# A change to a kernel

A Trainium2 kernel in raw Bass. Each change is traced through the code before it is run; then its result is given, and at the end why.

## The inputs

From the reference program:

~~~python
D_MODEL = 1024
BATCH = 1
SEQ = 512
DEPTH = 1
N_HEADS_A = D_MODEL // 128
HEAD_DIM_A = 64
A_QK_WIDTH = N_HEADS_A * 2 * HEAD_DIM_A
A_V_WIDTH = N_HEADS_A * 2 * HEAD_DIM_A
N_HEADS_B = D_MODEL // 128
DK_B = 128
DV_B = 128
B_QK_WIDTH = N_HEADS_B * DK_B
B_V_WIDTH = N_HEADS_B * DV_B
CONV_B = 4
CHUNK_B = 64
N_BRANCH = 2
D_FF = ((8 * D_MODEL // 3 + 127) // 128) * 128
CONV_FF = 3
D_PLE = 256
N_BUCKETS = 32
MAX_DISTANCE = 128
Q_BLOCK = 128
EPS = 1e-6
NEG_INF = -1e30
SPLITS = (A_QK_WIDTH, A_QK_WIDTH, A_V_WIDTH, B_QK_WIDTH, B_QK_WIDTH, B_V_WIDTH, B_V_WIDTH, N_HEADS_B, N_HEADS_B, N_BRANCH * D_MODEL)
D_IN = sum(SPLITS)
kernel_name = "hybrid_diffattn_gdn_convffn_block"
_drawn_inputs = setup_inputs
def setup_inputs(seed: int = 0) -> dict:
    key = jax.random.key(seed)
    ks = jax.random.split(key, 26)
    f32 = jnp.float32
    nrm = lambda k, shape, s: jax.random.normal(k, shape, f32) * s
    gain = lambda k, shape: 1.0 + 0.02 * jax.random.normal(k, shape, f32)
    dt = jnp.exp(jax.random.uniform(ks[10], (DEPTH, N_HEADS_B), f32, math.log(1e-3), math.log(1e-1)))
    return {
        "x": nrm(ks[0], (BATCH, SEQ, D_MODEL), 1.0),
        "p": nrm(ks[1], (DEPTH, BATCH, SEQ, D_PLE), 1.0),
        "w_in": nrm(ks[2], (DEPTH, D_MODEL, D_IN), D_MODEL ** -0.5),
        "attn_norm": gain(ks[3], (DEPTH, D_MODEL)),
        "qnorm_a": gain(ks[4], (DEPTH, HEAD_DIM_A)),
        "knorm_a": gain(ks[5], (DEPTH, HEAD_DIM_A)),
        "lam_a": nrm(ks[6], (DEPTH, 4, HEAD_DIM_A), 0.1),
        "subln_a": gain(ks[7], (DEPTH, 2 * HEAD_DIM_A)),
        "rel_bias": nrm(ks[8], (N_BUCKETS, N_HEADS_A), 0.3),
        "conv_b": nrm(ks[9], (DEPTH, CONV_B, 2 * B_QK_WIDTH + B_V_WIDTH), CONV_B ** -0.5),
        "a_log_b": jnp.log(jax.random.uniform(ks[11], (DEPTH, N_HEADS_B), f32, 1.0, 16.0)),
        "dt_bias_b": dt + jnp.log(-jnp.expm1(-dt)),
        "onorm_b": gain(ks[12], (DEPTH, DV_B)),
        "w_br_a": nrm(ks[13], (DEPTH, A_V_WIDTH, D_MODEL), A_V_WIDTH ** -0.5),
        "w_br_b": nrm(ks[14], (DEPTH, B_V_WIDTH, D_MODEL), B_V_WIDTH ** -0.5),
        "w_out": nrm(ks[15], (DEPTH, D_MODEL, D_MODEL), D_MODEL ** -0.5),
        "ffn_norm": gain(ks[16], (DEPTH, D_MODEL)),
        "w_up": nrm(ks[17], (DEPTH, D_MODEL, 2 * D_FF), D_MODEL ** -0.5),
        "conv_ff": nrm(ks[18], (DEPTH, CONV_FF, 2 * D_FF), CONV_FF ** -0.5),
        "conv_ff_bias": nrm(ks[19], (DEPTH, 2 * D_FF), 0.01),
        "w_down": nrm(ks[20], (DEPTH, D_FF, D_MODEL), D_FF ** -0.5),
        "ple_norm": gain(ks[21], (DEPTH, D_MODEL)),
        "w_ple_gate": nrm(ks[22], (DEPTH, D_MODEL, D_MODEL), D_MODEL ** -0.5),
        "w_ple_proj": nrm(ks[23], (DEPTH, D_PLE, D_MODEL), D_PLE ** -0.5),
    }
def setup_inputs(seed=0):
    import zlib
    import numpy as np
    out = dict(_drawn_inputs(seed))
    spreads = {}
    factors = {'attn_norm': 3.555,
     'qnorm_a': 7.974,
     'knorm_a': 6.906,
     'subln_a': 52.531,
     'onorm_b': 42.52,
     'ffn_norm': 12.279,
     'conv_ff_bias': 24.311,
     'ple_norm': 200.0,
     'rel_bias': 4.738,
     'p': 8.0,
     'w_ple_gate': 8.0,
     'w_ple_proj': 8.0}
    for name, (base, spread) in spreads.items():
        noise = np.random.default_rng([zlib.crc32(name.encode()), seed]).standard_normal(out[name].shape)
        drawn = base * np.exp(spread * noise) if base else spread * noise
        out[name] = __import__('jax').numpy.asarray(drawn.astype(out[name].dtype))
    for name, factor in factors.items():
        out[name] = (out[name] * factor).astype(out[name].dtype)
    return out
~~~

## The kernel

This version passes the check below. Parts that the changes do not touch are left out, as marked.

~~~python
import math
from contextlib import ExitStack
import numpy as np
import concourse.bass as bass
from concourse import mybir
F32 = mybir.dt.float32
F32R = mybir.dt.float32r
ALU = mybir.AluOpType
ACT = mybir.ActivationFunctionType
AX_X = mybir.AxisListType.X
P = 128
T = 512
NT = T // P
D = 1024
KD = D // P
H = 8
HEAD = 64
# ... lines 18 to 24 stand in the diff
KF = FF // P
PLE = 256
KP = PLE // P
PIECE = 2
EPS = 1e-6
NEG = -1e30
LAM_INIT = 0.8 - 0.6 * math.exp(0.0)
COLS = {"qa": 0, "ka": D, "va": 2 * D, "qb": 3 * D, "kb": 4 * D, "vb": 5 * D, "zb": 6 * D,
        "ba": 7 * D, "g0": 7 * D + 16, "g1": 8 * D + 16}
C_ID, C_FLIP, C_CUM, C_HALF, C_ONES, C_MASK, C_HOT = 0, 1, 2, 3, 4, 5, 6
# ... lines 35 to 39 left out
def constants():
# ... lines 41 to 47 left out
    put(C_HALF, j // HEAD == i // HEAD)
# ... lines 49 to 64 left out
        self.bank = bank
# ... lines 66 to 75 left out
    def at(self, n, turn=0):
        turn, n = turn + n // len(self.slots), n % len(self.slots)
        s, b = self.slots[n], self.banks[n]
        return Chunk(turn * len(self.slots) + (self.first + n), s,
                     turn * self.slots.count(s) + (self.slot0.get(s, 0) + self.slots[:n].count(s) + 1),
                     b, turn * self.banks.count(b) + (self.bank0.get(b, 0) + self.banks[:n].count(b)))
FIRST = ("qa", "ka", "va")
TURN = ("qb", "vb", "qa", "ka", "va", "zb")
LATE = ("qb", "vb", "zb")
KEY_BANKS = (5, 6, 7)
HEAD_BANKS = (1, 0, 2)
AHEAD = {"qa": 2, "ka": 2, "va": 2, "qb": 1, "vb": 1, "zb": 1}
class Stream:
    def __init__(self):
        self.count, self.slot, self.bank = 0, {}, {3: 1}
# ... lines 91 to 115 left out
def build(nc, x, p, w_in, attn_norm, qnorm_a, knorm_a, lam_a, subln_a, rel_bias, conv_b, a_log_b,
# ... lines 117 to 120 left out
    with ctx:
# ... lines 122 to 124 left out
        def sem(name):
            if name not in sems:
                sems[name] = ctx.enter_context(nc.semaphore(name))
            return sems[name]
# ... lines 129 to 139 left out
        LOW, UP = slice(0, HEAD), slice(HEAD, P)
        def strip(b):
            return slice(SUB * b, SUB * (b + 1))
# ... lines 143 to 178 left out
        dd = sb("dd", [P, ROWS, HEAD], F32, lead)
        xs = sb("xs", [P, SUB, SUB], F32, lead)
        li = sb("li", [P, SUB, SUB], F32, lead)
        prod = sb("prod", [P, 256], F32, lead)
        lt6 = sb("lt6", [P, ROWS, HEAD], F32, lead)
        lead.close()
        lead = ExitStack()
        sb("dd_again", [P, ROWS, HEAD], F32, lead)
# ... lines 187 to 194 left out
        qeg, at_ = (sb(n, [P, NT, P], F32, lead) for n in ("qeg", "at_"))
# ... lines 196 to 202 left out
        vbt = sb("vbt", [P, NT, P], F32, ws)
        dec, crow = (sb(n, [P, NT, P], F32, ws) for n in ("dec", "crow"))
        qb, vb = (sb(n, [P, T], F32, ws) for n in ("qb", "vb"))
# ... lines 206 to 209 left out
        eg, kT = (sb(n, [P, NT, P], F32, ws) for n in ("eg", "kT"))
        ksum, kln, kroot, kz, kzb = (sb(n, [P, ROWS], F32, ws) for n in ("ksum", "kln", "kroot", "kz", "kzb"))
        ast = sb("ast", [P, 16], F32, ws)
        decs, crows = (dec, dec2), (crow, crow2)
        us = vbt
# ... lines 215 to 235 left out
        bank = [ctx.enter_context(nc.psum_tensor(f"bank{b}", [P, T], F32)) for b in range(8)]
        def tiles(b):
            return bank[b][:, :].rearrange("p (t c) -> p t c", c=P)
        def groups(b, width):
            return bank[b][:, :].rearrange("p (n c) -> p n c", c=width)
        xf = o_a[:, 1:H + 1, :].rearrange("p h (t c) -> p (h t) c", c=P)
# ... lines 242 to 270 left out
        def halves_ob(h):
            return h < H - 2
# ... lines 273 to 279 left out
        def _(sp):
            def load(c, w, col0, k=KD, row0=0):
# ... lines 282 to 285 left out
                elif c.number > 3:
# ... lines 287 to 315 left out
            def rows_of(h):
                if h == 0:
                    sp.wait_ge(sem("key_rows_read"), H - 1)
                else:
                    sp.wait_ge(sem("rows_read"), h)
                    sp.wait_ge(sem("eg"), h)
# ... lines 322 to 385 left out
        def _(pool):
            def split(c, k=KD):
                pool.wait_ge(high_ready, c.number + 1)
                for k0 in range(0, k, PIECE):
                    ks = slice(k0, min(k0 + PIECE, k))
# ... lines 391 to 409 left out
            for h in range(H - 2):
                for n in range(len(TURN)):
                    both(stream.heads[h].at(n))
                    if h == 0 and n == 0:
                        pool.wait_ge(sem("turned_back"), 2)
                        pool.wait_ge(low_ready, stream.heads[0].at(0).number + 1)
                        for b in range(2):
                            pool.tensor_copy(xf[strip(b), :, strip(b)], li[strip(b), :, :]).then_inc(sem("xf_set"), 1)
# ... lines 418 to 436 left out
        def _(pe):
# ... lines 438 to 464 left out
                def step(self, n=1):
                    for _ in range(n):
                        while self.gens:
                            try:
                                next(self.gens[0])
                                break
                            except StopIteration:
                                self.gens.pop(0)
# ... lines 473 to 522 left out
            def key_products(h):
# ... lines 524 to 527 left out
                elif h < 3:
# ... lines 529 to 531 left out
                for t in range(NT):
                    s = slice(t * P, (t + 1) * P)
                    mm = pe.matmul(tiles(b)[:, t, :], key(h)[:, s], key(h)[:, s], start=True, stop=True)
# ... lines 535 to 560 left out
            def scores(h, i):
# ... lines 562 to 566 left out
                for j in range(2):
                    s = slice(64 * j, 64 * j + 64)
# ... lines 569 to 583 left out
            def k_turn(h):
                pe.wait_ge(sem("k_silu"), h + 1)
                if h > 0:
                    pe.wait_ge(sem("turned_read"), h)
                else:
                    pe.wait_ge(sem("lower"), H)
                for t in range(NT):
                    mm = pe.transpose(tiles(6)[:, t, :], key(h)[:, t * P:(t + 1) * P], ident)
                mm.then_inc(sem("kb_T"), 1)
            def ob_sum(h):
                if halves_ob(h):
# ... lines 595 to 611 left out
            def pair_low(g):
                b = (5, 7)[g]
                pe.wait_ge(sem("turned_back"), 1)
                for n in range(HALF):
                    m = g * HALF + n
                    at = slice(n * SUB, (n + 1) * SUB)
                    pe.matmul(bank[b][strip(1), at], dd[strip(0), m, SUB:2 * SUB], dd[strip(0), m, 0:SUB],
                              start=True, stop=True)
                    mm = pe.matmul(bank[b][strip(3), at], dd[strip(2), m, SUB:2 * SUB], dd[strip(2), m, 0:SUB],
                                   start=True, stop=True)
                mm.then_inc(sem("inverse_u"), 1)
            def pair_high(g):
                b = (5, 7)[g]
                pe.wait_ge(sem("turned_back"), 2)
                pe.wait_ge(sem("inverse_ui"), g + 1)
                for n in range(HALF):
                    m = g * HALF + n
                    at = slice(n * SUB, (n + 1) * SUB)
                    pe.matmul(bank[b][strip(0), at], dd[strip(1), m, 0:SUB], li[strip(1), m, :],
                              start=True, stop=True)
# ... lines 632 to 660 stand in the diff
                f.step(1)
                scores(0, 1)
                f.step(8)
                turn_w(0, 1)
                f.step(1)
                scores(0, 2)
                f.step(8)
                turn_w(0, 2)
                f.step(1)
                scores(0, 3)
# ... lines 671 to 682 left out
            def turn(h, at, fill, attention=True, more_a=True, steps=STEPS):
                a = h + 1
                f = Fill(*fill)
                before, scan = steps
                if attention:
# ... lines 688 to 690 left out
                f.step(before[0])
                pe.wait_ge(sem("q_silu"), h + 1)
                if h > 0:
                    pe.wait_ge(sem("ob_scaled"), h)
                    pe.wait_ge(sem("ob_sq"), h)
                else:
                    pe.wait_ge(sem("k_copied"), 1)
                for t in range(NT):
                    s = slice(t * P, (t + 1) * P)
                    mm = pe.matmul(tiles(6)[:, t, :], key(h)[:, s], qb[:, s], start=True, stop=True)
# ... lines 701 to 713 stand in the diff
                if attention:
                    scores(a, 1)
                pe.wait_ge(sem("vb_ready"), h + 1)
                pe.wait_ge(sem("qk_read"), h + 1)
                for t in range(NT):
# ... lines 719 to 729 stand in the diff
                    turn_w(a, 1)
                f.step(before[4])
# ... lines 732 to 748 stand in the diff
                pe.wait_ge(sem("xf_set"), 3)
                pe.wait_ge(sem("turned_read"), h + 1)
                pe.matmul(tiles(7)[:, 0, :], xf[:, h * NT, :], vbt[:, 0, :], start=True, stop=True).then_inc(sem("v_mm"), 1)
                if attention:
                    turn_w(a, 3)
                    v_turn(a)
                for t in range(NT):
                    ts = slice(t * P, (t + 1) * P)
                    if t > 0:
                        pe.wait_ge(sem("state"), h * 3 + t)
                        pe.matmul(tiles(7)[:, t, :], key(h)[:, ts], state[:, :], start=True, stop=True).then_inc(sem("ks"), 1)
                        pe.matmul(bank[6][:, ts], state[:, :], qeg[:, t, :], start=True, stop=False, skip_group_check=True)
                        f.step(scan[t][2])
                        pe.wait_ge(sem("v_rest"), h * 3 + t)
                        pe.matmul(tiles(7)[:, t, :], xf[:, h * NT + t, :], vbt[:, t, :], start=True, stop=True).then_inc(sem("v_mm"), 1)
# ... lines 764 to 769 left out
                    if t == 0 and attention:
                        pe.wait_ge(sem("k_copied"), a + 1)
                    mm = pe.matmul(bank[6][:, ts], us[:, t, :], at_[:, t, :], start=(t == 0), stop=True, skip_group_check=True)
# ... lines 773 to 775 left out
                    if t == 0 and attention:
                        attend(a)
                    if attention and t == (1 if halves_oa(a) else 2):
# ... lines 779 to 781 left out
                if attention:
# ... lines 783 to 789 left out
            for h in range(H - 2):
                turn(h, place(stream.heads[h], TURN), fill_of(stream.heads[h], TURN), steps=STEPS if h > 0 else STEPS_FIRST)
            turn(H - 2, place(stream.late, LATE), fill_of(stream.late, LATE) + [gemm(stream.mix_a.at(q, 0), hn_hi, hn_lo) for q in range(2)],
                 more_a=False, steps=STEPS_LATE)
# ... lines 794 to 800 left out
            f = turn(H - 1, None, fill, attention=False, more_a=False, steps=STEPS_LAST)
# ... lines 802 to 822 left out
            for n in range(KD):
                if n >= 2:
                    pe.wait_ge(sem("x1_ready"), n - 1)
                for t in range(NT):
                    mm = pe.transpose(tiles(5 + n % 2)[:, t, :], x_back[:, t, n * P:(n + 1) * P], ident)
# ... lines 828 to 834 left out
            for name, part in FFN_ORDER:
                first_k, k = 8 * FFN_HALF[part], FFN_PARTS[part]
                if name == "up":
# ... lines 838 to 844 left out
                    if part == 0:
                        pe.wait_ge(sem("p_in"), 16)
                        for c in range(KP):
                            for t in range(NT):
                                mm = pe.transpose(tiles(5 + c)[:, t, :], p_tok[:, t, c * P:(c + 1) * P], ident)
# ... lines 850 to 856 left out
            def turn_y(c, q):
                pe.wait_ge(sem("yT"), c + 2)
                for t in range(NT):
                    mm = pe.transpose(tiles(5)[:, t, :], yT[q][:, t * P:(t + 1) * P], ident)
# ... lines 861 to 876 left out
        def _(act):
            act.sem_inc(sem("a_exp"), 1)
            def done(ins, name, value):
                ins.then_inc(sem(name) if isinstance(name, str) else name, 1)
                act.wait_ge(sem(name) if isinstance(name, str) else name, value)
# ... lines 882 to 888 left out
            def high(c):
# ... lines 890 to 955 left out
            def softmax(h, i):
                w = (i + 1) * P
                act.wait_ge(sem("a_nmax"), h * 4 + (i + 1))
                act.wait_ge(sem("a_turned"), h * 4 + i + 1)
                for j in range(2):
                    done(nc.scalar.activation(pr[j][:, 0:w], bank[3 + j][:, 0:w], ACT.Exp,
                                              bias=ast[:, 2 + j:3 + j], scale=-1.0, accum_out=ast[:, 4 + j:5 + j]),
                         "a_exp", h * 8 + (2 * i + j + 1) + 1)
            def keep_w(h, i):
                act.wait_ge(sem("a_turned"), h * 4 + (i + 1) + 1)
                done(nc.scalar.activation(wT[:, 0:i + 1, i * P:(i + 1) * P], tiles(3)[:, 0:i + 1, :], ACT.Copy),
                     "a_wT", h * 4 + (i + 1))
# ... lines 968 to 970 left out
            def first_tap(h, n, c):
                act.wait_ge(product_ready, c.number + 1)
                if h > 0:
                    if n == 0:
                        act.wait_ge(sem("qk"), h)
                        act.wait_ge(sem("qeg"), h)
                    if n == 2:
                        act.wait_ge(sem("vb_T"), h)
                done(nc.scalar.activation((qb, key(h), vb)[n][:, :], bank[c.bank][:, :], ACT.Copy,
                                          scale=col(PA_CONV + 72 + 8 * n, h)), *stage("tap", h, n))
            def silu_exp(h, n):
                s = silu[h % 2 if n == 1 else 0][:, :]
                wait(act, *stage("b_conv", h, n))
                if n == 1 and h > 1:
                    act.wait_ge(sem("k_silu"), h - 1)
                if n == 0:
                    if h > 0:
                        act.wait_ge(sem("vb_ready"), h)
                    else:
                        act.wait_ge(sem("k_silu"), H)
                if n == 2:
                    act.wait_ge(sem("q_silu"), h + 1)
                link(nc.scalar.activation(s, (qb, key(h), vb)[n][:, :], ACT.Exp, scale=-1.0))
                sigmoid(s, *stage("b_sigmoid", h, n))
# ... lines 995 to 1004 left out
            def square_q(h):
# ... lines 1006 to 1008 left out
                link(nc.scalar.activation(sqb[h % 2][:, :], qb[:, :], ACT.Square))
            def k_copy(h):
# ... lines 1011 to 1013 left out
                done(nc.scalar.activation(kT[:, :, :], tiles(6), ACT.Copy), "k_copied", h + 1)
            def key_norms():
                act.wait_ge(sem("k_sums"), 1)
                link(nc.scalar.activation(kln[:, :], ksum[:, :], ACT.Ln, bias=sm[:, 28:29]))
                link(nc.scalar.activation(kroot[:, :], kln[:, :], ACT.Exp, scale=0.5))
# ... lines 1019 to 1027 left out
            def head_exps(h):
                act.wait_ge(sem("rows_in"), 16 * (h + 1))
                if h > 0:
                    act.wait_ge(sem("qeg"), h)
                nc.scalar.activation(egl[:, h % 2, :, :], crow[:, :, P - 1:P], ACT.Exp)
                done(nc.scalar.activation(eg[:, :, :], crow[:, :, :], ACT.Exp), "eg", h + 1)
            def decay_exp(h):
                act.wait_ge(sem("rows_read"), h + 1)
                done(nc.scalar.activation(dec[:, :, :], dec[:, :, :], ACT.Exp), "dec", h + 1)
# ... lines 1037 to 1045 left out
            def diagonals(h):
                m = slice(h * NT, (h + 1) * NT)
# ... lines 1048 to 1050 left out
            def place_rows():
                act.wait_ge(sem("xf_set"), 1)
                act.wait_ge(sem("turned_back"), 1)
                for b in (1, 0):
                    done(nc.scalar.activation(xf[strip(b), :, HEAD + SUB * b:HEAD + SUB * (b + 1)], dd[strip(b), :, 0:SUB], ACT.Copy),
                         "placed", 2 - b)
            def pair_sign(g):
                b, m = (5, 7)[g], slice(g * ROWS // 2, (g + 1) * ROWS // 2)
                act.wait_ge(sem("inverse_x"), g + 1)
                nc.scalar.activation(xf[strip(0), m, SUB:2 * SUB], groups(b, SUB)[strip(0), :, :], ACT.Copy, scale=-1.0)
                done(nc.scalar.activation(xf[strip(2), m, 3 * SUB:P], groups(b, SUB)[strip(2), :, :], ACT.Copy, scale=-1.0),
                     "placed", 3 + g)
            def place_columns():
                act.wait_ge(sem("turned_back"), 2)
                for b in (2, 3):
                    done(nc.scalar.activation(xf[strip(b), :, strip(b)], li[strip(b), :, :], ACT.Copy), "placed", b + 3)
            def half_take(g):
                b = (5, 7)[g % 2]
                act.wait_ge(sem("inverse_x"), g + 3)
                done(nc.scalar.activation(xf[LOW, 8 * g:8 * g + 8, UP], groups(b, HEAD)[LOW, :, :], ACT.Copy, scale=-1.0),
                     "xf_ready", g + 1)
            def first_decay():
                act.wait_ge(sem("rows_in"), 16)
                for t in range(NT):
                    ins = nc.scalar.activation(dec[:, t, :], crow[:, t, :], ACT.Relu,
                                               bias=gates[:, G_CUM, t, 0:1], scale=-1.0)
                done(ins, "rows_read", 1)
                done(nc.scalar.activation(dec[:, :, :], dec[:, :, :], ACT.Exp, scale=-1.0), "dec", 1)
# ... lines 1079 to 1086 left out
            def pair_copy(g):
                b = (5, 7)[g]
                act.wait_ge(sem("inverse_u"), g + 1)
                m = slice(g * ROWS // 2, (g + 1) * ROWS // 2)
                nc.scalar.activation(dd[strip(1), m, 0:SUB], groups(b, SUB)[strip(1), :, :], ACT.Copy)
                done(nc.scalar.activation(dd[strip(3), m, 0:SUB], groups(b, SUB)[strip(3), :, :], ACT.Copy), "inverse_ui", g + 1)
            def half_copy(g):
                b = (5, 7)[g % 2]
                act.wait_ge(sem("inverse_u"), g + 3)
                done(nc.scalar.activation(lt6[UP, 8 * g:8 * g + 8, :], groups(b, HEAD)[UP, :, :], ACT.Copy), "inverse_ui", g + 3)
            def lead_turn(at):
                softmax(0, 0)
                keep_w(0, 0)
                first_tap(0, 0, at("qb"))
                softmax(0, 1)
                keep_w(0, 1)
                first_tap(0, 2, at("vb"))
                head_exps(0)
                softmax(0, 2)
                silu_exp(0, 0)
                keep_w(0, 2)
                k_copy(0)
                prep_qk(1, 0, at("qa"))
                softmax(0, 3)
                silu_exp(0, 2)
                keep_w(0, 3)
                v_copy(0)
                prep_r(1, 0, at("qa"))
                first_decay()
                attention_square(0)
                prep_qk(1, 1, at("ka"))
                square_q(0)
# ... lines 1119 to 1125 stand in the diff
                    done(nc.scalar.activation(oa_hi[:, k, :], o_a[:, k, :], ACT.Copy), "o_high", k + 1)
            def turn(h, at, gate_at, attention=True, more_a=True):
                a = h + 1
                if not attention:
                    high_a(range(H - 1, H))
                if attention:
# ... lines 1132 to 1140 stand in the diff
                if attention:
# ... lines 1142 to 1166 stand in the diff
                    if more_a:
                        prep_r(h + 2, 0, at("qa"))
                    if not more_a:
                        high_a(range(2))
                    attention_square(a)
                    if more_a:
                        prep_qk(h + 2, 1, at("ka"))
                    decay_exp(a)
                    if not more_a:
# ... lines 1176 to 1190 left out
                if halves_ob(h):
                    ob_high(h)
                if not attention:
# ... lines 1194 to 1206 left out
            for h in range(H):
# ... lines 1208 to 1212 left out
                silu_exp(h, 1)
# ... lines 1214 to 1232 left out
            turn(H - 1, None, places[H - 1], attention=False, more_a=False)
            ob_r(H - 1)
            def mix(seg, n, made, used, ahead, own=2):
                for q in range(2):
# ... lines 1237 to 1241 left out
                    if q < own:
                        high(seg.at(q + 3, n))
                if own == 0:
                    act.wait_ge(low_ready, seg.at(5, n).number)
                for q in range(2, 4):
                    high(seg.at(q + 3, n))
# ... lines 1248 to 1265 left out
            for n in range(KD):
                split_x1(0, n, PA_FFN)
                high(stream.out.at(n + 3))
# ... lines 1269 to 1274 left out
            for name, part in FFN_ORDER:
                if name == "up":
                    seg = stream.up[part]
                    for pair in range(FFN_PARTS[part]):
                        f = FFN_FIRST[part] + pair
                        for q, u, v in ((0, u0, vr0), (1, u1, vr1)):
                            high(seg.at(2 * pair + q + 3))
# ... lines 1282 to 1293 left out
                elif part < 2:
                    with act.Fori(0, stream.down[part].turns) as n:
                        for q in range(4):
                            high(stream.down[part].at(q + 3, n))
                else:
                    for n in range(KD):
                        high(stream.down[part].at(n + 3))
# ... lines 1301 to 1303 left out
            def ple_turn(n, ahead):
                for q in range(4):
                    if q < ahead:
                        high(stream.ple.at(q + 3, n))
# ... lines 1308 to 1315 left out
        def _(dve):
# ... lines 1317 to 1321 left out
            def done(ins, name, value):
                ins.then_inc(sem(name) if isinstance(name, str) else name, 1)
                dve.wait_ge(sem(name) if isinstance(name, str) else name, value)
# ... lines 1325 to 1385 left out
            done(V.tensor_tensor(gt(G_A), turned[:, :, H:2 * H],
                                 dtb[:, :].unsqueeze(1).to_broadcast([P, NT, H]), ALU.add), "ba_gates", 3)
# ... lines 1388 to 1391 left out
            done(V.scalar_tensor_tensor(out=gt(G_G), in0=gt(G_U), scalar=-1.0,
                                        in1=alexp.unsqueeze(1).to_broadcast([P, NT, H]), op0=ALU.mult, op1=ALU.mult),
# ... lines 1394 to 1398 left out
            def prep(h, n):
                dve.wait_ge(sem("a_r"), h * 2 + (n + 1))
                dve.wait_ge(sem("a_scores"), h * 4 + 1)
                done(V.scalar_tensor_tensor(out=(qa, ka)[n][:, :], in0=(qa_raw, ka_raw)[n][:, :],
                                            scalar=(gq8, pt[:, PA_KN:PA_KN + 1])[n], in1=sqr[n][:, :],
                                            op0=ALU.mult, op1=ALU.mult), "qka_ready", h * 2 + (n + 1) + 1)
# ... lines 1405 to 1415 left out
            def low_ob(h):
                dve.wait_ge(sem("o_sq_high"), count_ob(h))
                done(V.tensor_tensor(ob_low[:, :], sqo[:, :], o_high[:, :].bitcast(F32), ALU.subtract),
                     "o_sq_low", count_ob(h))
            def maxima(h, i):
                w, near = (i + 1) * P, min(i + 1, 2) * P
                dve.wait_ge(sem("a_scores"), h * 4 + (i + 1) + 1)
                for j in range(2):
                    b = bank[3 + j]
                    ins = V.tensor_tensor(b[:, w - near:w], b[:, w - near:w], bias_of(h, near), ALU.subtract)
                link(ins)
                dve.wait_ge(sem("a_exp"), h * 8 + 2 * i + 1)
                for j in range(2):
                    ins = V.tensor_reduce(ast[:, 2 + j:3 + j], bank[3 + j][:, 0:w], AX_X, ALU.min)
                done(ins, "a_nmax", h * 4 + (i + 1))
            def bias_of(h, near):
                return bias[:, bass.ds(h, 1), 256 - near:256].rearrange("p a b -> p (a b)")
            def combine(h, i):
                w = (i + 1) * P
                dve.wait_ge(sem("a_exp"), h * 8 + (2 * i + 2) + 1)
                link(V.reciprocal(ast[:, 6:8], ast[:, 4:6]))
                link(V.tensor_scalar(pr[1][:, 0:w], pr[1][:, 0:w], ast[:, 7:8], nlam, ALU.mult, ALU.mult))
                done(V.scalar_tensor_tensor(out=pr[0][:, 0:w], in0=pr[0][:, 0:w], scalar=ast[:, 6:7],
                                            in1=pr[1][:, 0:w], op0=ALU.mult, op1=ALU.add), "a_w", h * 4 + (i + 1))
            def conv(h, n, c):
                y, src = (qb, key(h), vb)[n], bank[c.bank]
                def tap(j):
                    return col(PA_CONV + 24 * j + 8 * n, h)
                def middle(j):
                    back = 3 - j
                    if j == 2:
                        wait(dve, *stage("tap", h, n))
                    link(V.scalar_tensor_tensor(out=y[:, back:], in0=src[:, 0:T - back], scalar=tap(j),
                                                in1=y[:, back:], op0=ALU.mult, op1=ALU.add))
                def end():
                    done(V.scalar_tensor_tensor(out=y[:, 3:], in0=src[:, 0:T - 3], scalar=tap(0),
                                                in1=y[:, 3:], op0=ALU.mult, op1=ALU.add), bank_free[c.bank], c.uses + 1)
                    dve.sem_inc(sem(stage("b_conv", h, n)[0]), 1)
                return [lambda: middle(2), lambda: middle(1), end]
            def finish_silu(h, n):
                y = (qb, key(h), vb)[n]
                def end():
                    wait(dve, *stage("b_sigmoid", h, n))
                    s = silu[h % 2 if n == 1 else 0]
                    done(V.tensor_tensor(y[:, :], y[:, :], s[:, :], ALU.mult),
                         ("q_silu", "k_silu", "vb_ready")[n], h + 1)
                return [end]
            def steps(*lists):
                for some in lists:
                    for step in some:
                        step()
            def flat(t):
                return t[:, :, :].rearrange("p t c -> p (t c)")
# ... lines 1469 to 1474 left out
            def decay(h):
                dve.wait_ge(sem("rows_in"), 16 * (h + 1))
                decay_rows(h, dec, crow, "rows_read")
            def lower(h):
                b, d, m = KEY_BANKS[h % 3], decs[h % 2], slice(h * NT, (h + 1) * NT)
                dve.wait_ge(sem("kk"), h + 1)
                dve.wait_ge(sem("key_dec"), h + 1)
                V.tensor_tensor(lt6[LOW, m, :], tiles(b)[LOW, :, UP], d[LOW, :, UP], ALU.mult)
                V.tensor_tensor(dd[LOW, m, :], tiles(b)[LOW, :, LOW], d[LOW, :, LOW], ALU.mult)
                done(V.tensor_tensor(dd[UP, m, :], tiles(b)[UP, :, UP], d[UP, :, UP], ALU.mult), "lower", h + 1)
            def wide(t):
                return t[:, :, :].rearrange("p i j -> p (i j)")
            def gather():
                dve.wait_ge(sem("diagonals"), H)
                link(V.transpose(li[:, :, :], dd[:, :, 0:SUB].rearrange("p n i -> p i n")))
                done(V.transpose(ksum[:, :], wide(li)[:, 0:SUB * SUB:SUB + 1]), "k_sums", 1)
                link(V.memset(xs[:, :, :], 0.0))
            def scale_rows():
                dve.wait_ge(sem("k_root"), 1)
                link(V.tensor_tensor(kz[:, :].rearrange("p (h t) -> p h t", t=NT), kz[:, :].rearrange("p (h t) -> p h t", t=NT),
# ... lines 1495 to 1500 stand in the diff
                    n, w = SUB - 1 - j, j + 1
                    part = prod[:, 0:n * w].rearrange("p (i c) -> p i c", c=w)
                    link(V.tensor_tensor(part, li[:, w:SUB, j:w].to_broadcast([P, n, w]),
                                         xs[:, j:w, 0:w].to_broadcast([P, n, w]), ALU.mult))
                    link(V.tensor_tensor(xs[:, w:SUB, 0:w], xs[:, w:SUB, 0:w], part, ALU.subtract))
            def turn_back():
# ... lines 1507 to 1512 stand in the diff
                dve.wait_ge(sem("placed"), 3 + g)
                done(V.transpose(xf[strip(1), m, HEAD:HEAD + SUB], xf[strip(0), m, SUB:2 * SUB]), "pairs", g + 1)
            def first_mask():
                dve.wait_ge(sem("dec"), 1)
                link(V.tensor_tensor(dec[:, :, :], dec[:, :, :], cum.unsqueeze(1).to_broadcast([P, NT, P]), ALU.mult))
            def finish_ob(h):
                dve.wait_ge(sem("ob_r"), h + 1)
                done(V.tensor_tensor(dyn(o_b, h), dyn(o_b, h), sqo[:, :], ALU.mult), "ob_done", h + 2)
            def attention_scale(h):
                dve.wait_ge(sem("oa_r"), h + 1)
                done(V.scalar_tensor_tensor(out=dyn(o_a, h),
# ... lines 1524 to 1557 stand in the diff
                     "kb_read", h + 1)
            def turn(h, at, attention=True, more_a=True):
# ... lines 1560 to 1580 stand in the diff
                    low_a(range(7, H))
                dve.wait_ge(sem("vb_T"), h + 1)
                done(V.tensor_tensor(vbt[:, :, :], tiles(6), kroot[:, h * NT:(h + 1) * NT].unsqueeze(2).to_broadcast([P, NT, P]),
                                     ALU.mult), "turned_read", h + 1)
# ... lines 1585 to 1597 stand in the diff
                        low_qk(h + 2, 0)
                    combine(a, 3)
                    finish_z(h)
                else:
                    finish_ob(h - 1)
                    finish_z(h)
                side = []
                if attention:
                    side = finish_silu(a, 2)
                    if not more_a:
                        side += [lambda k=k: low_a((k,)) for k in range(NT - 1)]
                else:
                    side = [lambda: None] + [lambda q=q: mix_a(q, stream.mix_a.at(2 + q), sqr[q]) for q in range(2)]
                if more_a:
                    side += [lambda: low_oa(a), lambda: low_qk(h + 2, 1), lambda: prep(h + 2, 0)]
                dve.wait_ge(sem("v_mm"), h * NT + 1)
                done(V.tensor_copy(us[:, 0, :], tiles(7)[:, 0, :]), "vnew", h * NT + 1)
                for t in range(NT):
                    if t > 0:
                        dve.wait_ge(sem("ks"), h * 3 + t)
                        done(V.scalar_tensor_tensor(out=vbt[:, t, :], in0=tiles(7)[:, t, :],
                                                    scalar=gates[:, G_EXP, t, h:h + 1], in1=vbt[:, t, :],
                                                    op0=ALU.mult, op1=ALU.subtract), "v_rest", h * 3 + t)
                        dve.wait_ge(sem("v_mm"), h * NT + t + 1)
                        done(V.tensor_scalar(us[:, t, :], tiles(7)[:, t, :], -1.0, None, ALU.mult), "vnew", h * NT + t + 1)
                    if side:
                        side.pop(0)()
                    if t < NT - 1:
                        dve.wait_ge(sem("kv"), h * 3 + (t + 1))
                        if t == 0:
                            done(V.tensor_copy(state[:, :], bank[5][:, 0:P]), "state", h * 3 + 1)
                            if attention:
# ... lines 1630 to 1634 left out
                if attention:
                    attention_scale(a)
                if more_a:
                    prep(h + 2, 1)
# ... lines 1639 to 1643 left out
                if attention and not more_a:
                    low_a(range(NT - 1, 5))
# ... lines 1646 to 1648 left out
            def low_a(chunks):
                dve.wait_ge(sem("a_out"), H)
                for k in chunks:
                    dve.wait_ge(sem("o_high"), k + 1)
                    done(V.tensor_tensor(oa_lo[:, k, :], o_a[:, k, :], oa_hi[:, k, :].bitcast(F32), ALU.subtract),
                         "o_split", k + 1)
# ... lines 1655 to 1663 left out
            for h in range(H):
                steps(conv(h, 1, stream.keys.at(h)))
# ... lines 1666 to 1670 left out
                steps(finish_silu(h, 1))
            lower(H - 2)
            lower(H - 1)
            prep(0, 0)
# ... lines 1675 to 1681 left out
            turn(H - 1, None, attention=False, more_a=False)
            finish_ob(H - 1)
# ... lines 1684 to 1706 left out
            def low(stage, c, gain):
# ... lines 1708 to 1716 left out
            def behind(stage, k, gain):
                if k > 0:
                    low(stage, k - 1, gain)
# ... lines 1720 to 1732 left out
            low(0, KD - 1, PA_FFN)
# ... lines 1734 to 1761 left out
            for name, part in FFN_ORDER:
# ... lines 1763 to 1773 left out
                else:
# ... lines 1775 to 1784 left out
                    else:
# ... lines 1786 to 1792 left out
                        low(1, KD - 1, PA_PLE)
# ... lines 1794 to 1806 left out
            def turned_y(k):
                dve.wait_ge(sem("y_T"), k + 1)
                done(V.tensor_scalar(y_tok[:, :, bass.ds(k * P, P)], tiles(5), 1.0, None, ALU.mult), "y_ready", k + 1)
# ... lines 1810 to 1833 left out
~~~

## The check

Each version is built for the chip and then run in the instruction-level simulator with its race detector on. The run must end, and the outputs must be finite and agree with the reference within bounds. A version can fail by a data race, a semaphore race, a deadlock, NaN or inf, wrong values, a read of memory that it has not written, or a refusal by the build. The simulator fills memory that was never written with NaN and refuses most reads of bytes that still belong to an earlier tile.

## Change 1, to the kernel above

~~~diff
--- before.py
+++ after.py
@@ -18,7 +18,7 @@
 SUB = 32
 ROWS = 4 * H
 STEPS = ((2, 3, 1, 8, 1, 8, 1, 9), ((1, 1), (1, 1, 1), (1, 1, 1), (1, 1, 1)))
-STEPS_FIRST = ((2, 4, 1, 9, 1, 8, 1, 8), ((1, 1), (1, 1, 1), (1, 1, 1), (1, 1, 1)))
+STEPS_FIRST = ((2, 4, 1, 8, 1, 8, 1, 9), ((1, 1), (1, 1, 1), (1, 1, 1), (1, 1, 1)))
 STEPS_LATE = ((2, 3, 1, 7, 1, 8, 1, 8), ((0, 0), (1, 1, 1), (1, 1, 1), (1, 1, 1)))
 STEPS_LAST = ((2, 3, 2, 7, 1, 5, 1, 3), ((1, 1), (2, 2, 2), (2, 2, 2), (2, 2, 2)))
 FF = 2816
@@ -632,29 +632,33 @@
                     mm = pe.matmul(bank[b][strip(2), at], dd[strip(3), m, 0:SUB], li[strip(3), m, :],
                                    start=True, stop=True)
                 mm.then_inc(sem("inverse_x"), 1)
-            def half_low(g):
-                b = (5, 7)[g % 2]
-                pe.wait_ge(sem("placed"), 2)
-                pe.wait_ge(sem("pairs"), 1 if g < 2 else 2)
+            def low_half(m):
+                b = (5, 7)[m // 8 % 2]
+                at = slice(m % 8 * HEAD, (m % 8 + 1) * HEAD)
+                return pe.matmul(bank[b][UP, at], lt6[LOW, m, :], xf[LOW, m, UP], start=True, stop=True)
+            def high_half(m):
+                b = (5, 7)[m // 8 % 2]
+                at = slice(m % 8 * HEAD, (m % 8 + 1) * HEAD)
+                return pe.matmul(bank[b][LOW, at], lt6[UP, m, :], xf[UP, m, UP], start=True, stop=True)
+            def halves(g):
+                pe.wait_ge(sem("placed"), 2 if g < 0 else 6)
+                pe.wait_ge(sem("pairs"), 1 if g < 1 else 2)
+                if g >= 0:
+                    pe.wait_ge(sem("inverse_ui"), g + 3)
                 if g > 0:
                     pe.wait_ge(sem("ob_sum_read"), g)
                 for n in range(8):
-                    m = g * 8 + n
-                    mm = pe.matmul(bank[b][UP, n * HEAD:(n + 1) * HEAD], lt6[LOW, m, :], xf[LOW, m, UP],
-                                   start=True, stop=True)
-                mm.then_inc(sem("inverse_u"), 1)
-            def half_high(g):
-                b = (5, 7)[g % 2]
-                pe.wait_ge(sem("placed"), 6)
-                pe.wait_ge(sem("inverse_ui"), g + 3)
-                for n in range(8):
-                    m = g * 8 + n
-                    mm = pe.matmul(bank[b][LOW, n * HEAD:(n + 1) * HEAD], lt6[UP, m, :], xf[UP, m, UP],
-                                   start=True, stop=True)
-                mm.then_inc(sem("inverse_x"), 1)
+                    if g < H // 2 - 1:
+                        low = low_half(8 * g + 8 + n)
+                    if g >= 0:
+                        high = high_half(8 * g + n)
+                if g < H // 2 - 1:
+                    low.then_inc(sem("inverse_u"), 1)
+                if g >= 0:
+                    high.then_inc(sem("inverse_x"), 1)
             def lead_turn(at, fill):
                 f = Fill(*fill)
-                f.step(1)
+                f.step(2)
                 scores(0, 0)
                 f.step(6)
                 turn_w(0, 0)
@@ -701,13 +705,9 @@
                 mm.then_inc(sem("qk"), 1)
                 if h > 0 and not halves_ob(h - 1):
                     ob_sum(h - 1)
-                f.step(before[1] - 2 if h == 0 else before[1])
+                f.step(before[1])
                 if h > 0 and halves_ob(h - 1):
                     ob_sum(h - 1)
-                if h == 0:
-                    for g in range(2):
-                        pair_low(g)
-                        f.step(1)
                 if attention:
                     turn_w(a, 0)
                 f.step(before[2])
@@ -719,11 +719,11 @@
                     mm = pe.transpose(tiles(6)[:, t, :], vb[:, t * P:(t + 1) * P], ident)
                 mm.then_inc(sem("vb_T"), 1)
                 if h == 0:
-                    f.step(before[3] - 5)
-                    pair_high(0)
                     f.step(2)
-                    pair_high(1)
-                    f.step(3)
+                    pair_low(0)
+                    f.step(1)
+                    pair_low(1)
+                    f.step(before[3] - 3)
                 else:
                     f.step(before[3])
                 if attention:
@@ -732,17 +732,29 @@
                 if attention:
                     scores(a, 2)
                     k_turn(a)
-                if h < H // 2:
-                    half_low(h)
-                f.step(before[5])
+                if 0 < h < H // 2:
+                    halves(h)
+                if h == 0:
+                    f.step(1)
+                    pair_high(0)
+                    f.step(2)
+                    pair_high(1)
+                    f.step(before[5] - 3)
+                else:
+                    f.step(before[5])
                 if attention:
                     turn_w(a, 2)
-                if h < H // 2:
-                    half_high(h)
                 f.step(before[6])
                 if attention:
                     scores(a, 3)
-                f.step(before[7])
+                if h == 0:
+                    f.step(3)
+                    halves(-1)
+                    f.step(3)
+                    halves(0)
+                    f.step(before[7] - 6)
+                else:
+                    f.step(before[7])
                 if more_a:
                     qk_sum(h + 2, 0, at("qa"))
                 pe.wait_ge(sem("xf_ready"), min(h + 1, H // 2))
@@ -1119,7 +1131,6 @@
                 attention_root(0)
                 prep_r(1, 1, at("ka"))
                 prep_v(1, at("va"))
-                place_rows()
             def high_a(chunks):
                 for k in chunks:
                     act.wait_ge(sem("oa_done"), k + 2)
@@ -1132,9 +1143,6 @@
                     softmax(a, 0)
                 if h > 0:
                     ob_r(h - 1)
-                if h == 0:
-                    pair_copy(0)
-                    pair_copy(1)
                 if attention:
                     keep_w(a, 0)
                 gate_z(h, gate_at("zb"))
@@ -1142,25 +1150,35 @@
                     first_tap(a, 0, at("qb"))
                     softmax(a, 1)
                     if h == 0:
+                        pair_copy(0)
+                        pair_copy(1)
+                        place_rows()
+                    keep_w(a, 1)
+                    silu_exp(a, 0)
+                    if 0 < h < H // 2 - 1:
+                        half_copy(h + 1)
+                    if 0 < h < H // 2:
+                        half_take(h)
+                    softmax(a, 2)
+                    if h == 0:
                         pair_sign(0)
                         pair_sign(1)
-                    keep_w(a, 1)
-                    if h == 0:
+                        keep_w(a, 2)
                         place_columns()
-                    silu_exp(a, 0)
-                    if h < H // 2:
-                        half_copy(h)
-                    softmax(a, 2)
                     first_tap(a, 2, at("vb"))
                     head_exps(a)
-                    keep_w(a, 2)
-                    if h < H // 2:
-                        half_take(h)
+                    if h > 0:
+                        keep_w(a, 2)
                     k_copy(a)
+                    if h == 0:
+                        half_copy(0)
                     if more_a:
                         prep_qk(h + 2, 0, at("qa"))
                     square_q(a)
                     softmax(a, 3)
+                    if h == 0:
+                        half_copy(1)
+                        half_take(0)
                     silu_exp(a, 2)
                     keep_w(a, 3)
                     v_copy(a)
@@ -1495,6 +1513,7 @@
                                      gates[:, G_BETA, :, :].rearrange("p t h -> p h t"), ALU.mult))
                 link(V.transpose(kzb[:, :], kz[:, :]))
                 V.tensor_copy(wide(xs)[:, 0:SUB * SUB:SUB + 1], kzb[:, :])
+                prep(0, 1)
                 link(V.tensor_tensor(li[:, :, :], li[:, :, :], kzb[:, :].unsqueeze(2).to_broadcast([P, SUB, SUB]), ALU.mult))
             def substitute(j0, j1):
                 for j in range(j0, j1):
@@ -1507,6 +1526,7 @@
                 dve.wait_ge(sem("xf_set"), 1)
                 done(V.transpose(dd[:, :, 0:SUB].rearrange("p n c -> p c n"), xs[:, :, :].rearrange("p i c -> p c i")),
                      "turned_back", 1)
+            def turn_again():
                 done(V.transpose(li[:, :, :].rearrange("p n i -> p i n"), xs[:, :, :]), "turned_back", 2)
             def pair_turn(g):
                 m = slice(g * ROWS // 2, (g + 1) * ROWS // 2)
@@ -1524,34 +1544,31 @@
                                             in0=bank[3][:, :], scalar=gsub, in1=pr[1][:, :],
                                             op0=ALU.mult, op1=ALU.mult), "oa_done", h + 2)
             def lead_turn(at):
-                prep(0, 1)
-                substitute(0, 3)
                 maxima(0, 0)
-                substitute(3, 5)
+                substitute(0, 2)
                 combine(0, 0)
-                substitute(5, 8)
+                substitute(2, 4)
                 maxima(0, 1)
-                substitute(8, 10)
+                substitute(4, 6)
                 combine(0, 1)
                 steps(conv(0, 0, at("qb")))
                 maxima(0, 2)
-                substitute(10, 12)
+                substitute(6, 8)
                 combine(0, 2)
                 steps(conv(0, 2, at("vb")))
                 maxima(0, 3)
                 steps(finish_silu(0, 0))
-                substitute(12, 13)
+                substitute(8, 9)
                 combine(0, 3)
-                substitute(13, 18)
+                substitute(9, 14)
                 prep(1, 0)
-                substitute(18, 24)
+                substitute(14, 20)
                 steps(finish_silu(0, 2))
                 attention_scale(0)
-                substitute(24, 28)
+                substitute(20, 24)
+                prep(1, 1)
                 first_mask()
-                prep(1, 1)
-                substitute(28, 31)
-                turn_back()
+                substitute(24, 26)
             def key_decays(h):
                 dve.wait_ge(sem("k_copied"), h + 1)
                 done(V.tensor_tensor(kdec[:, :, :], kT[:, :, :], gcols(G_KD, h).to_broadcast([P, NT, P]), ALU.mult),
@@ -1560,21 +1577,29 @@
                 a = h + 1
                 if attention:
                     maxima(a, 0)
+                if h == 0:
+                    substitute(26, 28)
                 if h > 0 and halves_ob(h - 1):
                     low_ob(h - 1)
                 dve.wait_ge(sem("qk"), h + 1)
                 dve.wait_ge(sem("dec"), h + 1)
                 done(V.tensor_tensor(flat(at_), bank[6][:, :], flat(dec), ALU.mult), "qk_read", h + 1)
+                if h == 0:
+                    combine(a, 0)
+                    substitute(28, 31)
+                    turn_back()
                 dve.wait_ge(sem("eg"), h + 1)
                 done(V.tensor_tensor(flat(qeg), qb[:, :], flat(eg), ALU.mult), "qeg", h + 1)
-                if attention:
+                if attention and h > 0:
                     combine(a, 0)
-                else:
+                elif not attention:
                     low_a(range(5, 7))
                 if h > 0:
                     key_decays(h)
                 if attention:
                     maxima(a, 1)
+                    if h == 0:
+                        turn_again()
                     if h > 0:
                         finish_ob(h - 1)
                 else:
@@ -1585,13 +1610,14 @@
                 if attention:
                     combine(a, 1)
                     if h == 0:
-                        pair_turn(0)
-                        pair_turn(1)
                         key_decays(h)
                     steps(conv(a, 0, at("qb")))
                     maxima(a, 2)
                     steps(finish_silu(a, 0))
                     combine(a, 2)
+                    if h == 0:
+                        pair_turn(0)
+                        pair_turn(1)
                     steps(conv(a, 2, at("vb")))
                     maxima(a, 3)
                     if more_a:
~~~

### Trace

1. The hunks, in diff order.
- `STEPS_FIRST`: 34 fill steps, redistributed.
- `half_low`/`half_high` become `low_half`, `high_half`, `halves(g)`: banks 5 and 7, `lt6`, `xf`, semaphores `inverse_u`, `inverse_x`, `placed`, `pairs`.
- PE `lead_turn`: first `f.step` becomes 2.
- PE `turn`: `pair_low`, `pair_high` and the half products move later in turn 0.
- ACT: `place_rows()` leaves `lead_turn`; `pair_copy`, `place_rows`, `pair_sign`, `place_columns`, `half_copy` and `half_take` get new places.
- DVE: `prep(0, 1)` moves into `scale_rows`; `turn_back` is split, its `li` transpose becoming `turn_again`; `substitute` spreads into turn 0; `pair_turn` moves after `combine(a, 2)`.

2. Fill counts. Turn 0 takes 2, 4, 1, then 2+1+5=8, 1, then 1+2+5=8, 1, then 3+3+3=9: 34, the old total of 2+4+1+9+1+8+1+8. An extra step in the lead is harmless if the list is empty, since `step` loops only while `self.gens`.

3. Does every column of the substitution still run once? Lead: 0-2, 2-4, 4-6, 6-8, 8-9, 9-14, 14-20, 20-24, 24-26. Turn 0: 26-28, 28-31. All 31 columns, in order, on one engine with `link`. `prep(0, 1)` in `scale_rows` sits between two links and touches neither `li` nor `xs`; its done value is 3, after `prep(0, 0)` gives 2.

4. Do the half-product counts close? `inverse_u`: pair_low gives 1 and 2, `halves(-1)` 3, `halves(0)` 4, `halves(1)` 5, `halves(2)` 6; `half_copy(g)` waits for g+3. `inverse_ui`: pair_copy 1 and 2, `half_copy(0..3)` 3 to 6; `halves(3)` waits for 6, and `half_copy(3)` ran in turn 2. `inverse_x`: 1 and 2, then `halves(0..3)` 3 to 6, met by `half_take(g)` at g+3. For g=3 no low product is issued and ACT does no copy. The counts agree.

5. Banks 5 and 7. `halves(-1)` writes bank 5 partitions 64-127 while `pair_sign(0)` may read strip 2 there? It waits for `pairs` 1, and `pair_turn(0)` first waits for `placed` 3, which `pair_sign(0)` gives on completion. `halves(0)` writes bank 7 UP after `placed` 6, so `pair_sign(1)` is over. The scan writes `tiles(7)[:, 0, :]` after `xf_ready` 1, and ACT runs `half_copy(1)` before `half_take(0)`, so the bank 7 temporary is already read. In turn 1 `half_copy(2)` likewise precedes `half_take(1)`. Operands `pairs` 1 covers m 0..15, enough for low groups 0 and 1; `halves(1)` waits for 2.

6. Can the later `turned_back` 2 stall the build of weights? Pool waits for it after `both` of the first head chunk. DVE reaches `turn_again` after `maxima(1, 1)`, which needs `scores(1, 1)`, which PE issues after 2+4+1=7 fill steps. If those stay inside the first chunk there is no cycle. The length of a gemm in steps is in left-out lines, so this stays undecided; no cycle is visible.

7. SBUF reuse. `at_` and `qeg` are allocated in a later `lead` stack and are now written before `substitute(28, 31)` and `turn_again()`. Whether they share bytes with `xs` depends on lines 187 to 194, left out; nothing is concluded.

8. The removed `place_rows()` in the ACT lead. It reads `dd[strip(b), :, 0:SUB]` for b=1 and b=0 and writes `xf[strip(b), :, HEAD + SUB * b:HEAD + SUB * (b + 1)]`. Previously it ran at the end of the lead, before `pair_copy` in turn 0. In the new turn 0 the order is `pair_copy(0)`, `pair_copy(1)`, `place_rows()`. Does `pair_copy` touch the same bytes?

9. `pair_copy(g)` does `nc.scalar.activation(dd[strip(1), m, 0:SUB], groups(b, SUB)[strip(1), :, :], ACT.Copy)`. For g=0, m is 0..15; for g=1, m is 16..31. Together they overwrite partitions 32-63, all 32 rows, columns 0..31 of `dd`: exactly the b=1 source of `place_rows`. Each `pair_copy` ends in a `done` that waits for the later instruction of its pair on ACT's strict FIFO, so on every schedule the product is in place before `place_rows` reads.

10. What was there before? `turn_back` writes the turned inverse diagonal block into `dd[:, :, 0:SUB]`. `pair_low` multiplies strip 0's off-diagonal block by strip 0's inverse into bank strip 1, and `pair_copy` stores this intermediate over strip 1's inverse. `pair_high` rightly wants the intermediate; `place_rows` wants the inverse. It now copies the intermediate into `xf[strip(1), m, 96:128]`. The b=0 source, strip 0, is not overwritten and remains right.

11. Does a later write mend it? `pair_turn` writes `xf[strip(1), m, HEAD:HEAD + SUB]`, columns 64..95 only. Pool's copies write `xf[strip(b), :, strip(b)]`, columns 0..63. `half_take` writes columns 64..127 of LOW, but after `low_half` has used `xf[LOW, m, UP]` as its moving operand. So every chunk of every head gets a wrong low half product, a wrong `lt6` UP, and a wrong off-diagonal block of `xf`, which the scan multiplies with `vbt`.

12. Is it caught in another form? The read is ordered after the write on the same engine, with waits, so no race. The bytes are written and finite; no semaphore count changes. An intermediate product in place of a unit-type inverse block is no rounding error, and `o_b` carries a large gain (`onorm_b` times 42.52).

13. Weighing: the clobbered `dd` strip 1 is certain on every schedule. The alias of `xs` and the Pool wait are only possible and undecided. The semaphore chains traced otherwise close. The forecast is that the run ends with finite outputs that disagree with the reference through the gated-delta branch.

Verdict before the run: it gives wrong values (chance of passing: 4 in 100).

### Result

The version read memory that it had not written, or went out of bounds.

~~~text
RuntimeError: Attempt to read data for sbuf tensor xs (id: 63) accessed memory that's potentially conflicting with
  - at_ (line 123, 
~~~

## Trying a fix

The message, cut after "line 123,", says that a read of `xs` (id 63) meets bytes now claimed by `at_`. In turn 0 the DVE writes `at_` at `qk_read`, then runs `substitute(28, 31)` and `turn_back()`, and after the `qeg` write `turn_again()`; all read `xs`. Placing them there is the fault. `qeg` and `at_`, 2048 bytes each per partition, likely cover the 4096 of `xs`. Every use of `xs` must therefore precede both writes. Finishing right after `substitute(26, 28)`, before `combine(a, 0)`, also keeps ACT's `keep_w(a, 0)` and its followers behind the last use. A second fault stands in steps 8 to 11: `place_rows` must read `dd` before `pair_copy` overwrites strip 1, so it moves ahead of both copies.

~~~diff
--- before.py
+++ after.py
@@ -1151,7 +1151,7 @@
                     softmax(a, 1)
                     if h == 0:
+                        place_rows()
                         pair_copy(0)
                         pair_copy(1)
-                        place_rows()
                     keep_w(a, 1)
                     silu_exp(a, 0)
@@ -1579,5 +1579,7 @@
                     maxima(a, 0)
                 if h == 0:
-                    substitute(26, 28)
+                    substitute(26, 31)
+                    turn_back()
+                    turn_again()
                 if h > 0 and halves_ob(h - 1):
                     low_ob(h - 1)
@@ -1587,6 +1589,4 @@
                 if h == 0:
                     combine(a, 0)
-                    substitute(28, 31)
-                    turn_back()
                 dve.wait_ge(sem("eg"), h + 1)
                 done(V.tensor_tensor(flat(qeg), qb[:, :], flat(eg), ALU.mult), "qeg", h + 1)
@@ -1599,6 +1599,4 @@
                 if attention:
                     maxima(a, 1)
-                    if h == 0:
-                        turn_again()
                     if h > 0:
                         finish_ob(h - 1)
~~~

All 31 columns and both transposes now precede the `at_` and `qeg` writes, and `place_rows` copies the inverse before it is overwritten. `turned_back` still reaches 1 then 2, and `placed` 1 to 6, in the same order; neither moved wait needs a later event of its own engine. What remains is a left-out tensor over `prod` written in turn 0, or an unseen bank conflict in the later half products. These weigh less than the closed faults. Chance of passing: 77 in 100.

The patched version failed with a data race.

~~~text
RaceCondition: Single-core race (core 0)
WRITE(kdec) without proper synchronization with prior op READ(dd) which is PE instruction #603, but this WRITE is only synchronized with PE instructions through #583.
Prior Instruction I-2306 :  PE Matmult out=[dt.float32@bank5_set+16640:[[512, 32], [1, 32]]] in=[dt.float32@dd_set+512:[[2048, 32], [1, 32]], dt.float32@dd_set+544:[[2048, 32], [1, 32]]] start_tensor_calc=True stop_tensor_calc=True tile_size=(32, 32) tile_position=(0, 32) 
Current Instruction I-9233 : DVE TensorTensor wait:S[k_copied]>=1 out=[dt.float32@kdec_set:[[512, 128], [1, 512]]] in=[dt.float32@kT_set:[[512, 128], [1, 512]], dt.float32@gates_set+288:[[384, 128], [8, 4], [0, 128]]] op=AluOpType.mult  update:S[kb_read]++1
~~~

### A second try, on top of the first

The first fault is gone: no read of `xs` is refused. A second one, which it hid, now shows. The DVE writes `kdec` in `key_decays(0)` over bytes of `dd` that PE instruction #603 may still read, while the write is ordered only behind PE through #583. The read, at `dd_set+512` and `dd_set+544`, has m = 8 and writes strip 1 of bank 5: `pair_low(0)`. Before the change `key_decays(0)` followed `pair_turn(1)`, whose wait for `placed` 4 stands behind `pair_sign(1)`, `inverse_x` 2 and so all of `pair_high`, the last reader. The change moved `pair_turn` behind `combine(a, 2)` and left `key_decays(0)` behind. It has to follow `pair_turn(1)` again; a wait for `inverse_u` would miss the `pair_high` reads.

~~~diff
--- before.py
+++ after.py
@@ -1608,6 +1608,4 @@
                 if attention:
                     combine(a, 1)
-                    if h == 0:
-                        key_decays(h)
                     steps(conv(a, 0, at("qb")))
                     maxima(a, 2)
@@ -1617,4 +1615,5 @@
                         pair_turn(0)
                         pair_turn(1)
+                        key_decays(h)
                     steps(conv(a, 2, at("vb")))
                     maxima(a, 3)
~~~

`placed` 4 puts every PE and ACT access to `dd` before the `kdec` write, as in the passing kernel. `kb_read` 1 comes later; a likely waiter is `k_copy(1)`, which ACT reaches only after `pair_sign(1)` and `keep_w(1, 2)`, so no cycle is seen. The scan comes later still. The remaining risk is another left-out tensor over `dd`, `li` or `prod`, or a bank conflict in the regrouped half products. Chance of passing: 77 in 100.

The patched version passed the check.

The run passes, so nothing hidden remains that this check sees; the patched version was not run on a chip. The patch cures the race: `kdec` is written after the last reader of `dd`. The first try orders more than needed: it gives up the interleaving of `substitute(28, 31)` with `combine(a, 0)`. Moving both writes below `turn_again()` would also put every read of `xs` first, but whether every wait is then still met depends on left-out lines. That `qeg` shares `xs` was a guess, and no run tested the `place_rows` hunk alone.

## Why change 1 failed

The rule comes from the first message: the simulator refuses most reads, under the old name, of bytes that now hold another tensor. Before the change, `turn_back()` did both transposes inside `lead_turn`, ahead of every write in `turn`. A chip would be harmed (not run): `at_` values would enter the substitution.

The second rule: a write over bytes that another engine reads needs a wait that stands behind the last of those reads.

The trace in hindsight. Step 7 stopped short: "Whether they share bytes with `xs` depends on lines 187 to 194, left out; nothing is concluded." It is wrong about `qeg`, which is written after `substitute(28, 31)` and `turn_back()` and precedes only `turn_again()`. Printed lines carried it further: `lead.close()` behind `dd` and `xs`, then `qeg` and `at_` in a later `lead` stack. The old order, with every `xs` read inside `lead_turn`, pointed the same way.

Step 3 is too narrow: all 31 columns do run in order, but it did not ask what is written between them. Step 13 then ranked the overlay as only possible, below the `place_rows` fault, and its forecast that the run ends with finite outputs was false: the simulator refused a read first.

No step asked what `pair_turn` had protected. Step 1 lists its move, but `key_decays(0)`, which used to follow it, stayed behind and lost its order after the reads of `dd`.

Steps 8 to 11 name another fault that holds by the code (never run alone). The patched version does not have it, because `place_rows()` now stands before both `pair_copy` calls. The counts in steps 2, 4 and 5 recount correctly.

To carry over. When a change moves the last reads of a scratch tensor past its old phase, and that tensor's allocation stack was closed and reopened, add up the byte offsets of the new tenants and place each tenant's first write against every moved read. When a call that waits is moved, list the writes after it that relied on its wait, on every tensor that may share bytes.
